# A change to a kernel

A Trainium2 kernel in raw Bass. Each change is traced through the code before it is run; then its result is given, and at the end why.

## The inputs

From the reference program:

~~~python
D_MODEL = 1024
BATCH = 1
SEQ = 256
DEPTH = 2
GRID_W = 64
CTX_LEN = 256
EPS = 1e-6
CONV_DIM = 512
CONV_WIDTH = 31
MLSTM_HEADS = 4
MLSTM_QK = 64
MLSTM_V = 128
MLSTM_CHUNK = 64
AB_SIZES = (CONV_DIM, CONV_DIM, MLSTM_HEADS * MLSTM_QK, MLSTM_HEADS * MLSTM_QK,
            MLSTM_HEADS * MLSTM_V, MLSTM_HEADS * MLSTM_V, 4 * MLSTM_HEADS)
AB_IN = sum(AB_SIZES)
AB_OUT = CONV_DIM + MLSTM_HEADS * MLSTM_V
MLA_HEADS = 16
MLA_Q_LORA = 512
MLA_KV_LORA = 256
MLA_NOPE = 64
MLA_ROPE = 32
MLA_V = 64
MLA_QK = MLA_NOPE + MLA_ROPE
MLA_IN = MLA_Q_LORA + MLA_KV_LORA + MLA_ROPE
ROPE_BASE = 10000.0
ATTN_BLOCK = 128
FFN_DIM = 2816
FFN_CONV_WIDTH = 3
HEAD_DIM = 64
ROPE_THETA = 10000.0
SWA_HEADS = 16
SWA_KV_HEADS = 4
SWA_WINDOW = 128
SWA_BLOCK = 128
SWA_Q = SWA_HEADS * HEAD_DIM
SWA_KV = SWA_KV_HEADS * HEAD_DIM
SWA_IN = SWA_Q + 2 * SWA_KV
NSA_HEADS = 16
NSA_KV_HEADS = 4
CMP_LEN = 32
CMP_STRIDE = 16
CMP_HIDDEN = 256
SEL_BLOCK = 64
SEL_TOPN = 16
NSA_WINDOW = 512
def setup_inputs(seed=0):
    out = dict(first_inputs(seed))
    for name, value in second_inputs(seed + 1).items():
        if name != "x":
            out[name + "_2"] = value
    return out
def setup_inputs(seed=0):
    import zlib
    import numpy as np
    out = dict(_drawn_inputs(seed))
    spreads = {}
    factors = {'ab_conv_b': 6.993,
     'ab_ln_b': 8.0,
     'ab_head_gain': 3.324,
     'mla_q_norm': 7.595,
     'mla_kv_norm': 4.507,
     'mla_q_gain': 8.0,
     'mla_k_gain': 8.0,
     'ffn_conv_b': 6.928,
     'a_sinks_2': 22.32,
     'b_cmp_pos_k_2': 8.0,
     'b_cmp_pos_v_2': 3.825,
     'b_cmp_k_w1_2': 4.328,
     'b_cmp_k_w2_2': 3.83}
    for name, (base, spread) in spreads.items():
        noise = np.random.default_rng([zlib.crc32(name.encode()), seed]).standard_normal(out[name].shape)
        drawn = base * np.exp(spread * noise) if base else spread * noise
        out[name] = jnp.asarray(drawn.astype(out[name].dtype))
    for name, factor in factors.items():
        out[name] = (out[name] * factor).astype(out[name].dtype)
    return out
~~~

## The kernel

This version passes the check below. Parts that the changes do not touch are left out, as marked.

~~~python
import math
import numpy as np
import concourse.bass as bass
from concourse import mybir
from concourse.alu_op_type import AluOpType as ALU
F32 = mybir.dt.float32
F32R = mybir.dt.float32r
BF16 = mybir.dt.bfloat16
U32 = mybir.dt.uint32
ACT = mybir.ActivationFunctionType
AX = mybir.AxisListType
P = 128
D = 1024
KD = D // P
T = 256
TT = T // P
NTOK = 2 * T
CONV, TAPS = 512, 31
PAD = (TAPS - 1) // 2
HEADS_M, QK_M, V_M = 4, 64, 128
# ... lines 21 to 30 left out
GROUPS = 4
WIDE = 512 * GROUPS
# ... lines 33 to 40 left out
SLOT = 2048
UNIT = KD * P
DUNIT = 256
UPS = SLOT // UNIT
DPS = SLOT // DUNIT
DQ = D // DUNIT
PLAN = [
    ("ada_first", 8), ("ab_gates", 1), ("mixer", 50), ("ab_out", 4),
    ("ffn0_up", FC), ("ffn0_down", FC * DQ // DPS),
    ("mla_kv", 2), ("mla_q", 2), ("mla_ukv", 2), ("mla_uq", 3), ("mla_out", 4),
    ("ffn1_up", FC), ("ffn1_down", FC * DQ // DPS),
    ("swa_in", 6), ("swa_out", 4),
    ("swiglu_up", F2), ("swiglu_down", F2 * DQ // DPS),
# ... lines 54 to 63 stand in the diff
for _name, _count in PLAN:
    BASE[_name] = NSLOT
    NSLOT += _count
TABLE = [
    ("c", 16), ("over1024", P), ("ident", P), ("ada_b", 96), ("eps6", 1), ("conv_w", 4 * TAPS), ("conv_b", 4), ("ln_g", 4), ("ln_b", 4),
    ("head_gain", 4), ("gate_b", 1), ("q_norm", 4), ("kv_norm", 2), ("q_gain", QK_MLA),
# ... lines 70 to 85 left out
ARENA = 21280
def program(nc, stream, table, x_in, out, upto=None):
    ctx_sems = {}
    def sem(name):
        if name not in ctx_sems:
            ctx_sems[name] = nc.alloc_semaphore(name)
        return ctx_sems[name]
# ... lines 93 to 97 left out
    mods = nc.alloc_sbuf_tensor("mods", [P, 2, 48, 2], F32)
# ... lines 99 to 102 left out
    arena = nc.alloc_sbuf_tensor("arena", [P, ARENA], F32)
    arena_r = nc.alloc_sbuf_tensor_at("arena_r", [P, ARENA], F32R, offset=nc.sbuf_base - 4 * ARENA)
    ps = nc.alloc_psum_tensor("ps", [P, 8, 512], F32)
    def col(name):
        a, n = COL[name]
        if a >= NRES:
            return arena[:, ARENA - NTAB + a:ARENA - NTAB + a + n]
        return tab[:, a:a + n]
# ... lines 111 to 117 left out
    ident = col("ident")
# ... lines 119 to 124 left out
        def add(self, ins):
            ins.then_inc(self.sem, 1)
            self.n += 1
            return self.n
        def settle(self, n=None):
            self.eng.wait_ge(self.sem, self.n if n is None else n)
# ... lines 131 to 140 left out
    class Signals:
# ... lines 142 to 147 left out
        def __getitem__(self, key):
            return sem(f"{self.kind}_{key}")
        def wait(self, eng, key, n):
            eng.wait_ge(self[key], self.base[key] + n)
# ... lines 152 to 155 left out
    def ada_read(eng, n):
        eng.wait_ge(slot_read, BASE["mixer"] + MIXER.index(("ada", n)) + 1)
# ... lines 158 to 162 left out
    ring_of_cuts, cuts = [], {}
    class Cut:
# ... lines 165 to 179 left out
        def lead(self, act, g):
            if g >= self.nu:
                return
            n = slot_at(self.stage, g // UPS)
            act.eng.wait_ge(weights_ready[n % NS], 16 * (n // NS + 1))
            if g >= self.buffers:
                self.G.wait(act.eng, "product", g - self.buffers + 1)
            elif self.prev:
                self.prev.G.wait(act.eng, "product", self.prev.nu - self.buffers + g + 1)
            elif g == 0 and self.G.base["product"]:
                self.G.wait(act.eng, "product", 0)
            nc.scalar.activation(self.w_lead[:, self.buffer(g)], units(ring[:, n % NS, :])[:, g % UPS], ACT.Copy)\
              .then_inc(self.G["lead"], 1)
        def rest(self, dve, g):
            if g >= self.nu:
                return
            n = slot_at(self.stage, g // UPS)
            self.G.wait(dve.eng, "lead", g + 1)
            nc.vector.tensor_tensor(self.w_rest[:, self.buffer(g)], units(ring[:, n % NS, :])[:, g % UPS],
                                    self.w_lead[:, self.buffer(g)].bitcast(F32), ALU.subtract)\
              .then_inc(slot_read if g % UPS == UPS - 1 else self.G["rest"], 1)
        def input_lead(self, act, k, src):
            nc.scalar.activation(self.x_lead[:, k, :], src, ACT.Copy).then_inc(self.G["x_lead"], 1)
        def input_rest(self, dve, k, src):
            self.G.wait(dve.eng, "x_lead", k + 1)
            nc.vector.tensor_tensor(self.x_rest[:, k, :], src, self.x_lead[:, k, :].bitcast(F32), ALU.subtract)\
              .then_inc(self.G["x_rest"], 1)
        def unit(self, pe, g, dst, t0=0):
            if g % UPS == UPS - 1:
                pe.eng.wait_ge(slot_read, slot_at(self.stage, g // UPS) + 1)
            else:
                assert pe.slots.n == slot_at(self.stage, g // UPS)
                pe.slots.n += 1
                self.G.wait(pe.eng, "rest", g // UPS + 1)
# ... lines 214 to 240 left out
        def halves(self, pe, g):
            if g % UPS == UPS - 1:
                pe.eng.wait_ge(slot_read, slot_at(self.stage, g // UPS) + 1)
            else:
                assert pe.slots.n == slot_at(self.stage, g // UPS)
                pe.slots.n += 1
                self.G.wait(pe.eng, "rest", g // UPS + 1)
# ... lines 248 to 258 left out
    def hold(n, bank):
        for _ in range(n):
            nc.tensor.matmul(ps[:, bank, 0:T], col("over1024"), tab[:, 0:T], start=True, stop=True)
# ... lines 262 to 268 left out
    def start():
        def scalar(act):
            act.eng.wait_ge(sem("table_first"), 16)
            act.eng.wait_ge(sem("silu_c_zeroed"), 1)
            nc.scalar.activation(silu_c[:, :, 0:2], col("c").rearrange("p (k s) -> p k s", k=KD),
                                 ACT.Silu).then_inc(sem("silu_c_ready"), 1)
# ... lines 275 to 282 left out
            pe.eng.wait_ge(sem("table_first"), 16)
        def gpsimd(pool):
# ... lines 285 to 296 stand in the diff
            mm = nc.tensor.matmul(ps[32 * g:32 * g + 32, bank, :], silu_c[:, k, :], w[:, g, :],
                                  start=(k == 0), stop=(k == KD - 1))
        mm.then_inc(slot_read, 1)
    def ada_turn(pe, row, cols, turned):
        for j in range(4):
            mm = nc.tensor.transpose(cols(j), h[0:ROWS, row, j * P:(j + 1) * P], ident[0:ROWS, 0:ROWS])
        mm.then_inc(turned, 1)
    def ada_row_out(act, row, bank, signal):
        nc.scalar.activation(h[0:ROWS, row, :], ps[0:ROWS, bank, :], ACT.Copy).then_inc(signal, 1)
    def ada_vectors(dve, n, cols, taken):
# ... lines 307 to 309 left out
        nc.vector.tensor_tensor(mods[:, layer, lo:lo + BLOCKS, :].rearrange("p (g j) s -> p g j s", g=GROUPS), cols,
                                b.to_broadcast([P, GROUPS, BLOCKS // GROUPS, 2]), ALU.add).then_inc(taken, 1)
# ... lines 312 to 316 left out
    def later_product(pe, n):
# ... lines 318 to 320 left out
        elif k == 0:
            pe.eng.wait_ge(sem("ada_row"), m + 1)
        ada_product(pe, k, 7)
    def later_turn(pe, m):
        pe.eng.wait_ge(sem("ada_row"), m + 2)
        if m:
            pe.eng.wait_ge(sem("ada_taken"), m + 1)
# ... lines 328 to 339 stand in the diff
            .rearrange("p j (g c) -> p g j c", g=GROUPS)[:, :, :, 30:32]
        ada_vectors(dve, m + 1, cols, sem("ada_taken"))
    def first_row_out(act):
        slots_read(act.eng, "ada_first", KD)
        ada_row_out(act, 4, 0, sem("ada_row"))
    def ada_first(norm_products, norm_squares, norm_scaling):
        def tensor(pe):
# ... lines 347 to 350 left out
            pe.eng.wait_ge(sem("ada_row"), 1)
            ada_turn(pe, 4, lambda j: ps[:, 7, j * P:j * P + ROWS], sem("ada_turned"))
# ... lines 353 to 355 left out
        def vector(dve):
            norm_scaling(dve)
            dve.eng.wait_ge(sem("ada_turned"), 1)
            cols = ps[:, 7, :].rearrange("p (j g c) -> p g j c", j=4, g=GROUPS)[:, :, :, 0:2]
            ada_vectors(dve, 0, cols, sem("ada_taken"))
        return dict(name="ada_first", tensor=tensor, scalar=scalar, vector=vector)
    def modulate(name, layer, c0, shift, after, bank, feeds=None, weights={}, meanwhile=None, alone=False, held=0):
        W = NTOK - c0
        G = Signals("norm", name, square=KD, added=0 if alone else 5, var=KD if alone else 3, std=1, scaled=KD, h=KD * (2 if c0 == 0 else 1))
        segs = [(0, 0), (T, 1)] if c0 == 0 else [(T, 1)]
        sq, std, rstd, tmp = carve(4 * W, W, W, KD * W)
        sq = sq.rearrange("p (k t) -> p k t", k=4)
        tmp = tmp.rearrange("p (k t) -> p k t", k=KD)
        made = Progress()
        def squares(act, n):
            for k in made.up_to("square", n):
                after(act.eng, k + 1)
                if k >= 4:
                    G.wait(act.eng, "var" if alone else "added", k - 3)
                nc.scalar.activation(sq[:, home(k), :], x[:, k, c0:NTOK], ACT.Square).then_inc(G["square"], 1)
        def home(k):
            return k % 4 if alone or k == 0 else 1 + (k - 1) % 3
        def adds(dve, n):
            for k in made.up_to("add", min(n, 6)):
                if k and not alone:
                    G.wait(dve.eng, "square", k + 1)
# ... lines 382 to 385 left out
        def sums(pe, n):
            for k in made.up_to("sum", n):
                if alone or k >= 6:
                    G.wait(pe.eng, "square", k + 1)
# ... lines 390 to 393 left out
                nc.tensor.matmul(ps[:, bank, 0:W], col("over1024"), sq[:, 0 if k == 5 and not alone else home(k), :],
                                 start=(k == (0 if alone else 5)), stop=(k == KD - 1)).then_inc(G["var"], 1)
        def scalar(act):
            squares(act, KD)
            G.wait(act.eng, "var", KD if alone else 3)
            nc.scalar.activation(std, ps[:, bank, 0:W], ACT.Sqrt, bias=col("eps6")).then_inc(G["std"], 1)
# ... lines 400 to 409 left out
            for k in range(KD):
                G.wait(act.eng, "scaled", k + 1)
                for t0, s in segs:
                    nc.scalar.activation(h[:, k, t0:t0 + T], tmp[:, k, t0 - c0:t0 - c0 + T], ACT.Identity,
                                         scale=mods[:, layer, (shift + 1) * 8 + k, s:s + 1],
                                         bias=mods[:, layer, shift * 8 + k, s:s + 1])\
# ... lines 416 to 423 left out
        def vector(dve):
            adds(dve, KD)
            G.wait(dve.eng, "std", 1)
# ... lines 427 to 429 left out
            for k in range(KD):
                nc.vector.tensor_tensor(tmp[:, k, :], x[:, k, c0:NTOK], rstd, ALU.mult)\
                  .then_inc(G["scaled"], 1)
# ... lines 433 to 443 left out
    def mixer0():
        UW = T + 2 * PAD
        (u0, u, qk, v1, sig_o, gi, lfs, cum, rows, mx, neg, zero, gcol, ecol, dg, dec, hs, tmp) = carve(
            4 * 2 * UW, 4 * NTOK, 4 * NTOK, 4 * HEADS_M * (V_M + 1), 4 * NTOK, NTOK, NTOK, NTOK, NTOK,
            NTOK, NTOK, NTOK, 4 * P, 32, 4 * P, 2 * 4 * NTOK // 2 * 1, 4 * NTOK, 4 * NTOK)
# ... lines 449 to 452 left out
        sig_o = sig_o.rearrange("p (b t) -> p b t", b=4)
# ... lines 454 to 456 left out
        decs = [a.rearrange("p (j t) -> p j t", j=4) for a in (dec, parts_f[:, 0:4 * NTOK])]
        hs = hs.rearrange("p (t h v) -> p t h v", t=4, h=HEADS_M)
        tmp4 = tmp.rearrange("p (t h v) -> p t h v", t=4, h=HEADS_M)
        sg = tmp.rearrange("p (b t) -> p b t", b=4)
# ... lines 461 to 466 stand in the diff
               1: {0: [(2, 4)], 1: [(0, 1), (2, 4)], 2: [], 3: [(2, 3)]}}
        sources = {d: {t: [j for j in range(4) if any(a <= t < b for a, b in spans[d][j])]
                       for t in range(4)} for d in (0, 1)}
        name = "mix0"
        C = Cut(name, "ab", NTOK, 20)
        N = Signals("norm", name + "_conv", mean=1, square=4, var=1, centred=4, std=1, scaled=4)
        def tensor(pe):
# ... lines 474 to 478 left out
                    mm.then_inc(slot_read, 1)
            C.opening(pe, [(ps[:, 0, :], 0), (ps[:, 1, :], 0)], gates)
# ... lines 481 to 488 stand in the diff
                    eng.wait_ge(sem("conv_in_ready"), b - 1)
                for c in range(2):
# ... lines 491 to 531 left out
            def row(i):
# ... lines 533 to 536 left out
                nc.tensor.matmul(ps[:, 4, :], ident[rr, 64 * d + hd:64 * d + hd + 1].to_broadcast([HEADS_M, P]),
                                 neg[rr, :], start=True, stop=True).then_inc(sem("m_row_done"), 1)
            eng.wait_ge(sem("m_sig_o_ready"), 4)
            eng.wait_ge(sem("m_gcol_ready"), 1)
            row(0)
# ... lines 542 to 555 stand in the diff
                    for n, j in enumerate(src):
                        c = (t % 2) * 256
                        mm = nc.tensor.matmul(ps[:, 5 + t // 2, c:c + V_M + 1], decs[i % 2][:, j, t * P:(t + 1) * P],
                                              v1[:, j, hd, :], start=(n == 0), stop=(n == len(src) - 1))
# ... lines 560 to 580 stand in the diff
            warm(act, ACT.Sigmoid)
            eng.wait_ge(sem("table_ready"), 16)
            for b in range(4):
# ... lines 584 to 589 left out
            nc.scalar.activation(gi, ps[:, 4, :], ACT.Identity, bias=col("gate_b")).then_inc(sem("gates_taken"), 1)
            eng.wait_ge(sem("gates_taken"), 1)
            act.add(nc.scalar.activation(lfs, gi, ACT.Abs))
            act.settle()
            act.add(nc.scalar.activation(rows, lfs, ACT.Exp, scale=-1.0))
# ... lines 595 to 607 stand in the diff
                nc.scalar.activation(v1[:, t, :, 0:V_M], ps[:, bank, :].rearrange("p (h v) -> p h v", h=HEADS_M),
# ... lines 609 to 616 stand in the diff
            nc.scalar.activation(gcol[:, :, :], ps[:, 3, :].rearrange("p (t r) -> p t r", t=4), ACT.Copy)\
              .then_inc(sem("m_gcol_ready"), 1)
            eng.wait_ge(sem("m_gcol_ready"), 1)
            for d in range(2):
                ins = nc.scalar.activation(ecol[:, :, d, :], gcol[:, :, 32 + 64 * d:32 + 64 * d + HEADS_M], ACT.Exp)
            ins.then_inc(sem("m_ecol_ready"), 1)
            for i in range(2 * HEADS_M):
# ... lines 624 to 629 left out
                for j in range(4):
                    bias = gcol[:, j, 64 * d + hd:64 * d + hd + 1]
                    for a, b in off[d][j]:
                        nc.scalar.activation(dec[:, j, a * P:b * P], ps[:, 4, a * P:b * P], ACT.Exp, bias=bias)
                for j in range(4):
                    ins = nc.scalar.activation(dec[:, j, j * P:(j + 1) * P], dg[:, j, :], ACT.Exp,
                                               bias=gcol[:, j, 64 * d + hd:64 * d + hd + 1])
                ins.then_inc(sem("m_decay_ready"), 1)
                if d == 0 and hd:
                    squares_of(act, hd - 1)
# ... lines 640 to 665 stand in the diff
                act.add(nc.scalar.activation(squared, hs[:, t, hd, :], ACT.Square,
                                             accum_out=small[:, HEADS_M * t + hd:HEADS_M * t + hd + 1]))
# ... lines 668 to 674 left out
        def vector(dve):
# ... lines 676 to 685 left out
            last, made = [0] * 4, [0] * 4
# ... lines 687 to 748 left out
            for g in range(8 + C.buffers, 20):
                C.rest(dve, g)
                piece = pieces.pop(0) if pieces else None
                if piece:
# ... lines 753 to 759 stand in the diff
                nc.vector.tensor_tensor(dg[:, :, :], ps[:, 4, :].rearrange("p (j t) -> p j t", j=4),
                                        sm[:, d:d + 1, :].to_broadcast([P, 4, P]), ALU.add)\
                  .then_inc(sem("m_diag_ready"), 1)
            diagonal(0)
            for i in range(2 * HEADS_M):
# ... lines 765 to 772 left out
                                                      ps[:, j, a * P:b * P], ALU.mult)
                ins.then_inc(sem("m_weights_ready"), 1)
# ... lines 775 to 782 stand in the diff
                o = ps[:, 5:7, :].rearrange("p a (b c) -> p (a b) c", b=2)
                sc = small[:, 32:36].rearrange("p (t o) -> p t o", o=1)
                sc2 = small[:, 36:40].rearrange("p (t o) -> p t o", o=1)
                dve.add(nc.vector.tensor_scalar(sc, o[:, :, V_M:V_M + 1], -1.0, None, ALU.mult))
                dve.settle()
                dve.add(nc.vector.tensor_tensor(sc, o[:, :, V_M:V_M + 1], sc, ALU.max))
# ... lines 789 to 793 left out
                dst = hs if d == 0 else tmp4
                nc.vector.tensor_tensor(dst[:, :, hd, :], o[:, :, 0:V_M], sc2.to_broadcast([P, 4, V_M]), ALU.mult)\
                  .then_inc(sem("m_h_taken"), 1)
                if d == 1:
                    eng.wait_ge(sem("m_h_taken"), i + 1)
# ... lines 799 to 830 stand in the diff
        W = NTOK - c0
        src = h if src is None else src
        C = Cut(name, plan, W, KD)
# ... lines 834 to 839 left out
        B = C.buffers
        late = name == "mix0_out"
        begun = HEADS_M if late else 0
        def scalar(act):
# ... lines 844 to 850 left out
            for m in range(KD):
                norms[then]["act"](act, m)
                if m + B < KD:
                    C.lead(act, m + B)
                elif nxt and m < KD - 1:
                    cuts[nxt].lead(act, m + B - KD)
# ... lines 857 to 864 stand in the diff
                norms[then]["dve"](dve, m)
                if m + B < KD:
                    C.rest(dve, m + B)
                elif nxt and m < KD - 1:
                    cuts[nxt].rest(dve, m + B - KD)
# ... lines 870 to 881 left out
    def ffn(name, nblk, c0, conv, layer, gate, then=None, nxt=None):
        W = NTOK - c0
# ... lines 884 to 888 left out
        C = Cut(name, f"{name}_up", W, NU + ND)
# ... lines 890 to 999 left out
    def attention(name, steps, shape, scores, blocks_of, av, out_copy, factors, exp_scale, before, at, side=None, nxt=None):
# ... lines 1001 to 1044 left out
        def early(s):
# ... lines 1046 to 1051 left out
        def scalar(act):
            for s in range(steps + 4):
# ... lines 1054 to 1058 left out
                if s < steps:
# ... lines 1060 to 1063 left out
                    for e in range(2):
                        for r in range(nseg):
                            c = e * nseg + r
                            ins = nc.scalar.activation(p[:, s % 2, e, r * W:(r + 1) * W],
                                                       ps[:, bank(s, e), r * W:(r + 1) * W], ACT.Exp,
                                                       scale=exp_scale, bias=st[:, s % 2, 4 + c:5 + c],
# ... lines 1070 to 1081 left out
        def vector(dve):
# ... lines 1083 to 1099 left out
            def scaled(n):
# ... lines 1101 to 1111 left out
                nc.vector.tensor_tensor(v, v, rec.rearrange("p (e r o) -> p e r o", e=2, o=1)
                                        .to_broadcast([P, 2, nseg, W]), ALU.mult).then_inc(G["probs"], 1)
# ... lines 1114 to 1133 left out
    def mla_proj():
# ... lines 1135 to 1153 left out
        S = lambda s: sem(f"mla_{s}")
        KVR = KVL + ROPE
        def tensor(pe):
# ... lines 1157 to 1178 left out
            def products(n):
                kind, t = tiles[n]
                if n:
                    eng.wait_ge(S("taken"), sum(took[:n]))
# ... lines 1183 to 1232 left out
        def chunk_done(eng, n, c):
            kind, t = tiles[n]
# ... lines 1235 to 1243 left out
        def turned_out(n, c, on_act):
            kind, t = tiles[n]
# ... lines 1246 to 1249 left out
            if on_act:
                nc.scalar.activation(dst, src, ACT.Identity, scale=gain).then_inc(S("turned_act"), 1)
            else:
                nc.vector.tensor_scalar(dst, src, gain, None, ALU.mult).then_inc(S("turned_dve"), 1)
        def scalar(act):
# ... lines 1255 to 1274 left out
            def fill(n):
                kind, t = tiles[n]
# ... lines 1277 to 1294 left out
            def square(n):
                kind, t = tiles[n]
                if n:
                    eng.wait_ge(S("ss"), n)
                if kind == "k":
                    eng.wait_ge(S("tile"), n + 1)
                    eng.wait_ge(S("taken"), sum(took[:n]) + 2)
                else:
                    eng.wait_ge(S("taken"), sum(took[:n + 1]))
                nc.scalar.activation(sq[:, :, :], tile2[:, n % 2], ACT.Square).then_inc(S("sq"), 1)
            eng.wait_ge(S("kr"), 1)
            fill(0)
            for n in range(len(tiles)):
                eng.wait_ge(S("ss"), n + 1)
                nc.scalar.activation(st[:, 16:32], st[:, 0:16], ACT.Sqrt, scale=1.0 / QK_MLA, bias=col("eps6"))\
                  .then_inc(S("rms"), 1)
# ... lines 1311 to 1315 left out
        def vector(dve):
# ... lines 1317 to 1343 left out
            for n, (kind, t) in enumerate(tiles):
# ... lines 1345 to 1347 left out
                eng.wait_ge(S("rms"), n + 1)
# ... lines 1349 to 1394 left out
    def layer_norm(name, after, which, banks, feeds=None, alone=False, held=0):
        G = Signals("norm", name, added=0 if alone else 5, mean=1, square=KD, var=1, centred=KD, std=1, scaled=KD, x=KD)
        sq, cen, std, rstd = carve(KD * T, KD * T, T, T)
        sq = sq.rearrange("p (k t) -> p k t", k=KD)
        cen = cen.rearrange("p (k t) -> p k t", k=KD)
        made = Progress()
# ... lines 1401 to 1408 left out
        def means(pe, n):
            for k in made.up_to("mean", n):
# ... lines 1411 to 1419 left out
                if k == KD - 1:
                    mm.then_inc(G["mean"], 1)
        def tensor(pe):
            means(pe, KD)
            for k in range(KD):
                G.wait(pe.eng, "square", k + 1)
                mm = nc.tensor.matmul(ps[:, banks[1], 0:T], col("over1024"), sq[:, k, :], start=(k == 0), stop=(k == KD - 1))
            mm.then_inc(G["var"], 1)
            hold(held, banks[0])
        def vector(dve):
            adds(dve, KD)
            after(dve.eng, KD)
            G.wait(dve.eng, "mean", 1)
            for k in range(KD):
                nc.vector.tensor_tensor(cen[:, k, :], x[:, k, T:NTOK], ps[:, banks[0], 0:T], ALU.subtract)\
                  .then_inc(G["centred"], 1)
            G.wait(dve.eng, "std", 1)
            dve.add(nc.vector.reciprocal(rstd, std))
            dve.settle()
            G.wait(dve.eng, "square", KD)
            for k in range(KD):
                nc.vector.tensor_tensor(cen[:, k, :], cen[:, k, :], rstd, ALU.mult).then_inc(G["scaled"], 1)
# ... lines 1442 to 1448 left out
        def scalar(act):
# ... lines 1450 to 1461 left out
            for k in range(KD):
                G.wait(act.eng, "scaled", k + 1)
                nc.scalar.activation(x[:, k, T:NTOK], cen[:, k, :], ACT.Identity, scale=g[:, which, k:k + 1],
                                     bias=b[:, which, k:k + 1]).then_inc(G["x"], 1)
# ... lines 1466 to 1471 left out
    def rotations(name, jobs, tb, copied):
# ... lines 1473 to 1477 left out
        def tensor(pe, n):
            kind, src = jobs[n][0:2]
# ... lines 1480 to 1495 left out
        def vector(dve, n):
            kind, src, dst = jobs[n]
# ... lines 1498 to 1516 left out
        def scalar(act, n):
            kind, _, dst = jobs[n]
# ... lines 1519 to 1529 left out
        def rest(dve, n):
            kind, _, dst = jobs[n]
            if kind not in ("q", "k"):
                return
            R.wait(dve.eng, "lead", heads.index(n) + 1)
            t = pair(tb[:, n % 2, 2])
            if kind == "q":
                ins = nc.vector.tensor_tensor(dst[1], t, dst[0].bitcast(F32), ALU.subtract)
            else:
                for e in range(2):
                    rows = slice(64 * e, 64 * e + 64)
                    ins = nc.vector.tensor_tensor(dst[2 * e + 1][rows], t[rows], dst[2 * e][rows].bitcast(F32),
                                                  ALU.subtract)
            ins.then_inc(R["rest"], 1)
# ... lines 1544 to 1584 left out
        C = Cut(name, "swa_in", T, 10)
        def copied(eng, n):
            H.wait(eng, "copied", 2 if n < 2 else 2 * (n - 1) + 2)
        turn, rotate, lead, rest, rotated = rotations("swa_rot", jobs, tb, copied)
# ... lines 1589 to 1673 left out
    def nsa():
# ... lines 1675 to 1683 left out
        NB = KV2 * NCMP
# ... lines 1685 to 1696 left out
        hg = parts_f[0:NB, 1920:1920 + 512].rearrange("p (n c) -> p n c", n=2)
# ... lines 1698 to 1703 left out
        S = lambda s: sem(f"nsa_{s}")
        H = Signals("heads", name, copied=16, v=TT, zeroed=3)
        C = Cut(name, "nsa_in", T, 16)
# ... lines 1707 to 1716 left out
        turn, rotate, lead, rest, rotated = rotations("nsa_rot", jobs, tb, copied)
# ... lines 1718 to 1770 left out
        def scalar(act):
# ... lines 1772 to 1782 left out
            for t in range(TT):
                nc.scalar.activation(v[:, t, :, :, :].rearrange("p n g (o c) -> p (n g) o c", o=2),
                                     ps[:, t, :].rearrange("p (a o c) -> p a o c", a=2 * KV2, o=1)
                                     .to_broadcast([P, 2 * KV2, 2, HD]), ACT.Copy).then_inc(H["v"], 1)
# ... lines 1787 to 1791 left out
            for n in range(2):
                slots_read(eng, "nsa_cmp", 2 * (n + 1))
                nc.scalar.activation(hg[:, n, :], ps[0:NB, n, 0:CMP_HID], ACT.Gelu_apprx_tanh).then_inc(S("gelu"), 1)
# ... lines 1795 to 1813 left out
            nc.scalar.activation(vcc.rearrange("p g (o c) -> p g o c", o=2),
                                 ps[:, 1, 0:KV2 * HD].rearrange("p (g o c) -> p g o c", g=KV2, o=1)
                                 .to_broadcast([P, KV2, 2, HD]), ACT.Copy).then_inc(S("vcc"), 1)
# ... lines 1817 to 1872 left out
        def scores(s, b):
            i = s // 2 % 2
            W = (i + 1) * P
# ... lines 1876 to 1922 left out
        def cmp_vector(dve, s, G):
# ... lines 1924 to 1927 left out
            if s == 0:
# ... lines 1929 to 1931 left out
                nc.vector.tensor_tensor(cs, s3, bc(cst[:, 0:32]), ALU.subtract).then_inc(S("cmp_less"), 1)
# ... lines 1933 to 1956 left out
        def cmp_scalar(act, s, G):
            if s == 0:
                act.eng.wait_ge(S("cmp_less"), 1)
                nc.scalar.activation(sc, sc, ACT.Exp, scale=HD ** -0.5).then_inc(S("cmp_exp"), 1)
# ... lines 1961 to 1974 left out
    def moe():
# ... lines 1976 to 2014 left out
        S = lambda s: sem(f"moe_{s}")
# ... lines 2016 to 2057 left out
        def tensor(pe):
# ... lines 2059 to 2099 left out
            with eng.Fori(0, n) as r:
# ... lines 2101 to 2106 left out
                def hidden_turn(g):
# ... lines 2108 to 2110 left out
                    else:
                        eng.wait_ge(S("sum"), r * 4 + 4)
# ... lines 2113 to 2117 left out
                for g in range(NG):
# ... lines 2119 to 2133 left out
                    if g == 2:
                        eng.wait_ge(S("sg"), r + 1)
# ... lines 2136 to 2138 left out
                eng.wait_ge(S("sum"), r * 4 + 6)
# ... lines 2140 to 2154 left out
        def scalar(act):
# ... lines 2156 to 2177 left out
            with eng.Fori(0, n) as r:
                def lead(i):
                    b = i // 2 % RING
                    eng.wait_ge(arrived[b], r * (16 * NSL // RING) + 16 * (before_moe[b] + i // 2 // RING + 1))
                    eng.wait_ge(S("product"), r * NC + (i + 1))
                    nc.scalar.activation(w_lead[i % CUTS], buffers[b][:, (i % 2) * UNIT:(i % 2 + 1) * UNIT],
                                         ACT.Copy).then_inc(S("lead"), 1)
# ... lines 2185 to 2192 left out
                for g in range(NG):
# ... lines 2194 to 2198 left out
                    nc.scalar.activation(t1[:, g % 2, :], ps[:, 2 * (g % 2), :], ACT.Silu).then_inc(S("silu"), 1)
# ... lines 2200 to 2220 left out
        def vector(dve):
# ... lines 2222 to 2229 left out
            nc.vector.tensor_tensor(sm[:, 0:2], mx8[:, :, 1], mx8[:, :, 0], ALU.subtract).then_inc(S("diff"), 1)
# ... lines 2231 to 2286 left out
            for m in range(2):
                nc.vector.tensor_scalar(x[:, 4 * m:4 * m + 4, 0:T], x[:, 4 * m:4 * m + 4, T:NTOK], ALPHA, None,
                                        ALU.mult).then_inc(S("sum"), 1)
            nc.vector.memset(gcol, 0.0)
            nc.vector.memset(GT[:, :].bitcast(F32), 0.0).then_inc(S("GT"), 1)
            for t in range(TT):
                eng.wait_ge(S("tok_lead"), t + 1)
                nc.vector.tensor_tensor(tok_rest[:, t, :, :],
                                        ps[:, 2 + 2 * t:4 + 2 * t, :].rearrange("p a (k c) -> p (a k) c", c=P),
                                        tok_lead[:, t, :, :].bitcast(F32), ALU.subtract).then_inc(S("tok_rest"), 1)
# ... lines 2297 to 2307 left out
            def sums(r):
                eng.wait_ge(S("sum"), r * 4 + 2)
                for j in range(4):
                    eng.wait_ge(S("spread"), r * 4 + (j + 1))
                    acc = x[:, 2 * j:2 * j + 2, 0:T]
                    nc.vector.tensor_tensor(acc, ps[:, (6, 7, 4, 5)[j], :].rearrange("p (m t) -> p m t", m=2), acc,
                                            ALU.add).then_inc(S("sum"), 1)
# ... lines 2315 to 2317 left out
            with eng.Fori(0, n) as r:
                def rest(i):
                    eng.wait_ge(S("lead"), r * NC + (i + 1))
                    nc.vector.tensor_tensor(w_rest[i % CUTS],
                                            buffers[i // 2 % RING][:, (i % 2) * UNIT:(i % 2 + 1) * UNIT],
                                            w_lead[i % CUTS].bitcast(F32), ALU.subtract)\
                      .then_inc(slot_read if i % 2 else S("rest"), 1)
# ... lines 2325 to 2336 left out
                ins.then_inc(S("sg"), 1)
# ... lines 2338 to 2363 left out
            eng.wait_ge(S("sum"), n * 4 + 6)
            for k in range(KD):
                nc.vector.tensor_copy(x[:, k, T:NTOK], x[:, k, 0:T]).then_inc(S("x"), 1)
        return dict(name="moe", tensor=tensor, scalar=scalar, vector=vector, sync=extra_slots)
    def add(*items):
        for s in items:
            stages.append(s)
# ... lines 2371 to 2377 stand in the diff
                     first_row_out, alone=True)
    norm0.pop("tensor")
    add(start(), ada_first(norms["mix0_mod"]["pe"], norms["mix0_mod"]["act"], norm0.pop("vector")))
    add(norm0, mixer0())
    add(out_proj("mix0_out", "ab_out", 0, mixer0_ready, 0, 2, then="ffn0_mod", nxt="ffn0_up"))
# ... lines 2383 to 2414 left out
    with nc.Block() as block:
        @block.sync
        def _(sp):
# ... lines 2418 to 2421 left out
            sp.dma_start(arena[:, ARENA - NTAB + NRES:ARENA], table[:, NRES:NTAB]).then_inc(sem("start_masks_in"), 16)
# ... lines 2423 to 2436 left out
            sp.dma_start(out, x[:, :, T:NTOK] if upto is None else x[:, :, :]).then_inc(out_stored, 16)
# ... lines 2438 to 2450 left out
def blocks(w):
    k, m = w.shape[0] // P, w.shape[1] // P
    return w.reshape(k, P, m, P).transpose(2, 1, 0, 3).reshape(m, P, k * P)
# ... lines 2454 to 2469 left out
def weight_stream(i):
    ab = i["ab_w_in"][0]
    cuts = np.cumsum([0, 512, 512, 256, 256, 512, 512, 16])
# ... lines 2473 to 2484 left out
    ada = [rows_of(i["ada_w"][layer][:, WIDE * c:WIDE * (c + 1)], 1) for layer in range(2) for c in range(6 * D // WIDE)]
    ab_slots = np.concatenate([slots_of(u) for u in (pairs(a, g), blocks(q), blocks(k), rows_of(v, 4), blocks(o))])
    ada_slots = np.concatenate(ada[1:])
    parts = {
# ... lines 2489 to 2495 stand in the diff
        "mla_ukv": [np.concatenate([rows_of(a[:, 512 * n:512 * n + 512], 2) for a in (uk, uv) for n in range(2)])],
        "mla_out": [blocks(i["mla_w_out"][0])],
        "swa_in": [blocks(sw[:, 1024:1280]), blocks(sw[:, 0:1024]), rows_of(sw[:, 1280:1536], 8)],
        "swa_out": [blocks(i["a_w_out_2"][0])],
# ... lines 2500 to 2621 left out
~~~

## The check

Each version is built for the chip and then run in the instruction-level simulator with its race detector on. The run must end, and the outputs must be finite and agree with the reference within bounds. A version can fail by a data race, a semaphore race, a deadlock, NaN or inf, wrong values, a read of memory that it has not written, or a refusal by the build. The simulator fills memory that was never written with NaN and refuses most reads of bytes that still belong to an earlier tile.

## Change 1, to the kernel above

~~~diff
--- before.py
+++ after.py
@@ -54,10 +54,12 @@
     ("nsa_in", 10), ("nsa_cmp", 4), ("nsa_out", 4),
     ("moe", NEXP * (F2 + F2 * DQ // DPS)),
 ]
-BETWEEN = 16
+GAPS = (3, 3, 2) * 3
+BETWEEN = sum(GAPS)
+AFTER = {_n + 1: range(sum(GAPS[:_n]), sum(GAPS[:_n + 1])) for _n in range(9)}
 MIXER = [("ab", 0)]
 for _n in range(1, 10):
-    MIXER += [("ab", _n)] + [("ada", _m) for _m in range(2 * _n - 2, min(2 * _n, BETWEEN))]
+    MIXER += [("ab", _n)] + [("ada", _m) for _m in AFTER[_n]]
 MIXER += [("ada", _m) for _m in range(BETWEEN, 40)]
 BASE = {}
 NSLOT = 0
@@ -285,12 +287,13 @@
             nc.gpsimd.memset(silu_c[:, :, :], 0.0).then_inc(sem("silu_c_zeroed"), 1)
         return dict(name="start", scalar=scalar, vector=vector, tensor=tensor, gpsimd=gpsimd)
     LATER = 2 * 6 * D // WIDE - 1
-    EACH = (LATER * KD - BETWEEN) // (2 * HEADS_M)
+    EACH = -(-(LATER * KD - BETWEEN) // (2 * HEADS_M - 2))
     ROWS = 32 * (GROUPS - 1) + 2
     def ended(i):
-        early = [i] if i < BETWEEN // KD else []
-        return early + [m for m in range(BETWEEN // KD, LATER)
+        return [m for m in range(BETWEEN // KD, LATER)
                         if BETWEEN + EACH * i <= KD * (m + 1) - 1 < BETWEEN + EACH * (i + 1)]
+    def turned_in(i):
+        return [m for m in range(LATER) if i == max([m] + [n for n in range(2 * HEADS_M) if m in ended(n)])]
     def ada_product(pe, k, bank):
         w = pe.slots.take().rearrange("p (g c) -> p g c", g=GROUPS)
         for g in range(GROUPS):
@@ -328,12 +331,12 @@
         def cols(j):
             at = 256 * (j % 2) + V_M + 1
             return ps[:, 5 + j // 2, at:at + ROWS]
-        ada_turn(pe, 4 + m % 2, cols, sem("ada_turned"))
+        ada_turn(pe, 4 + m % 3, cols, sem("ada_turned"))
     def later_row_out(act, m):
         ada_read(act.eng, KD * (m + 1) - 1)
-        if m >= 2:
-            act.eng.wait_ge(sem("ada_turned"), m)
-        ada_row_out(act, 4 + m % 2, 7, sem("ada_row"))
+        if m >= 3:
+            act.eng.wait_ge(sem("ada_turned"), m - 1)
+        ada_row_out(act, 4 + m % 3, 7, sem("ada_row"))
     def later_vectors(dve, m):
         dve.eng.wait_ge(sem("ada_turned"), m + 2)
         cols = ps[:, 5:7, :].rearrange("p a (b c) -> p (a b) c", b=2)[:, :, V_M + 1 - 30:V_M + 1 - 30 + P]\
@@ -461,6 +464,7 @@
         sm = col("m_mask").rearrange("p (d t) -> p d t", d=2)
         small = nc.alloc_sbuf_tensor("m_small", [P, 64], F32)
         squared = h[:, 0, 0:V_M]
+        squared_u = arena[:, 0:4 * NTOK].rearrange("p (b t) -> p b t", b=4)
         spans = {0: {0: [(0, 4)], 1: [(1, 4)], 2: [(2, 4)], 3: [(3, 4)]},
                  1: {0: [(0, 1), (2, 4)], 1: [(0, 4)], 2: [(2, 3)], 3: [(2, 4)]}}
         off = {0: {0: [(1, 4)], 1: [(2, 4)], 2: [(3, 4)], 3: []},
@@ -481,8 +485,7 @@
             def between(g):
                 if g % UPS == 0:
                     eng.wait_ge(slot_read, slot_at("ab", g // UPS) + 1)
-                    for kind, n in MIXER[MIXER.index(("ab", g // UPS)) + 1:MIXER.index(("ab", g // UPS + 1))
-                                         if g // UPS < 9 else 0]:
+                    for n in AFTER[g // UPS]:
                         later_product(pe, n)
             for b in range(1, 4):
                 if b >= 2:
@@ -542,14 +545,26 @@
             scores(0)
             for i in range(2 * HEADS_M):
                 hd, d = i // 2, i % 2
-                for n in range(BETWEEN + EACH * i, BETWEEN + EACH * (i + 1)):
+                for n in range(BETWEEN + EACH * i, min(BETWEEN + EACH * (i + 1), LATER * KD)):
                     later_product(pe, n)
                 if i + 1 < 2 * HEADS_M:
                     row(i + 1)
+                if i == 2 * HEADS_M - 2:
+                    eng.wait_ge(sem("ada_row"), LATER + 1)
+                    eng.wait_ge(sem("conv_done"), 1)
+                    for b in range(4):
+                        mm = nc.tensor.matmul(ps[:, 7, :], col("over512"), u[:, b, :], start=(b == 0), stop=(b == 3))
+                    mm.then_inc(N["mean"], 1)
+                if i == 2 * HEADS_M - 1:
+                    N.wait(eng, "centred", 4)
+                    for b in range(4):
+                        N.wait(eng, "square", b + 1)
+                        mm = nc.tensor.matmul(ps[:, 7, :], col("over512"), squared_u[:, b, :], start=(b == 0), stop=(b == 3))
+                    mm.then_inc(N["var"], 1)
                 eng.wait_ge(sem("m_weights_ready"), i + 1)
                 if i:
                     eng.wait_ge(sem("m_h_taken"), i)
-                for m in ended(i):
+                for m in turned_in(i):
                     later_turn(pe, m)
                 for t in range(4):
                     src = sources[d][t]
@@ -560,21 +575,13 @@
                 mm.then_inc(sem("m_h_done"), 1)
                 if d == 1 and hd + 1 < HEADS_M:
                     scores(hd + 1)
+            hold(12, 7)
             eng.wait_ge(sem("m_h_taken"), 2 * HEADS_M)
-            eng.wait_ge(sem("conv_done"), 1)
-            for b in range(4):
-                mm = nc.tensor.matmul(ps[:, 7, :], col("over512"), u[:, b, :], start=(b == 0), stop=(b == 3))
-            mm.then_inc(N["mean"], 1)
-            eng.wait_ge(sem("m_hs_ready"), 1)
             for hd in range(HEADS_M):
+                eng.wait_ge(sem("m_hs_ready"), hd + 1)
                 for t in range(4):
-                    mm = nc.tensor.transpose(ps[:, hd, t * P:(t + 1) * P], hs[:, t, hd, :], ident)
+                    mm = nc.tensor.transpose(ps[:, 2 + hd, t * P:(t + 1) * P], hs[:, t, hd, :], ident)
                 mm.then_inc(sem("m_hT_done"), 1)
-            for b in range(4):
-                N.wait(eng, "square", b + 1)
-                mm = nc.tensor.matmul(ps[:, 4, :], col("over512"), sg[:, b, :], start=(b == 0), stop=(b == 3))
-            mm.then_inc(N["var"], 1)
-            hold(18, 7)
             eng.wait_ge(sem("mods1_ready"), 2)
         def scalar(act):
             eng = act.eng
@@ -595,13 +602,15 @@
             act.settle()
             nc.scalar.activation(lfs, rows, ACT.Ln, bias=1.0).then_inc(sem("m_ln_ready"), 1)
             for n, bank in enumerate((5, 6, 0, 1)):
+                if n == 0:
+                    later_row_out(act, 0)
                 C.lead(act, 8 + n + C.buffers)
-                if n == 1:
-                    later_row_out(act, 0)
                 C.done(eng, 8 + n + 1)
                 nc.scalar.activation(qk[:, n, :], ps[:, bank, :], ACT.Copy,
                                      scale=(1.0 if n < 2 else QK_M ** -0.5)).then_inc(sem("m_qk_ready"), 1)
             for j in range(12, 16):
+                if j == 14:
+                    later_row_out(act, 1)
                 C.lead(act, j + C.buffers)
             C.done(eng, 16)
             for t, bank in enumerate((2, 3, 5, 6)):
@@ -609,8 +618,8 @@
                                      ACT.Copy).then_inc(sem("m_v_ready"), 1)
             for n, bank in enumerate((0, 1, 4, 2)):
                 C.lead(act, 16 + n + C.buffers)
-                if n == 1:
-                    later_row_out(act, 1)
+                if n == 3:
+                    later_row_out(act, 2)
                 C.done(eng, 16 + n + 1)
                 nc.scalar.activation(sig_o[:, n, :], ps[:, bank, :], ACT.Sigmoid).then_inc(sem("m_sig_o_ready"), 1)
             eng.wait_ge(sem("m_cols_done"), 1)
@@ -640,26 +649,28 @@
                 for m in ended(i):
                     if m >= BETWEEN // KD:
                         later_row_out(act, m)
+                if i == 2 * HEADS_M - 2:
+                    for g in range(2):
+                        cuts["ab_out"].lead(act, g)
+                    for b in range(4):
+                        N.wait(eng, "centred", b + 1)
+                        nc.scalar.activation(squared_u[:, b, :], u[:, b, :], ACT.Square).then_inc(N["square"], 1)
             warm(act, ACT.Sqrt)
+            N.wait(eng, "var", 1)
+            nc.scalar.activation(gi, ps[:, 7, :], ACT.Sqrt, bias=col("eps6")).then_inc(N["std"], 1)
             squares_of(act, HEADS_M - 1)
             act.settle()
             nc.scalar.activation(small[:, 16:32], small[:, 0:16], ACT.Sqrt, scale=1.0 / V_M, bias=col("eps6"))\
               .then_inc(sem("m_rms_ready"), 1)
-            for b in range(4):
-                N.wait(eng, "centred", b + 1)
-                nc.scalar.activation(sg[:, b, :], u[:, b, :], ACT.Square).then_inc(N["square"], 1)
-            cuts["ab_out"].lead(act, 0)
-            N.wait(eng, "var", 1)
-            nc.scalar.activation(gi, ps[:, 4, :], ACT.Sqrt, bias=col("eps6")).then_inc(N["std"], 1)
             warm(act, ACT.Silu)
-            for hd in range(HEADS_M):
-                eng.wait_ge(sem("mix0_cat_h"), hd + 1)
-                cuts["ab_out"].input_lead(act, hd, h[:, hd, :])
-            for b in range(4):
-                N.wait(eng, "scaled", b + 1)
-                nc.scalar.activation(h[:, 4 + b, :], u[:, b, :], ACT.Silu, scale=col("ln_g")[:, b:b + 1],
-                                     bias=col("ln_b")[:, b:b + 1]).then_inc(sem("mix0_cat"), 1)
-            cuts["ab_out"].lead(act, 1)
+            for b in range(5):
+                if b < 4:
+                    N.wait(eng, "scaled", b + 1)
+                    nc.scalar.activation(h[:, b, :], u[:, b, :], ACT.Silu, scale=col("ln_g")[:, b:b + 1],
+                                         bias=col("ln_b")[:, b:b + 1]).then_inc(sem("mix0_cat"), 1)
+                if b:
+                    eng.wait_ge(sem("mix0_cat"), b)
+                    cuts["ab_out"].input_lead(act, b - 1, h[:, b - 1, :])
         def squares_of(act, hd):
             act.eng.wait_ge(sem("m_head_ready"), hd + 1)
             for t in range(4):
@@ -753,7 +764,7 @@
                     piece()
                 taps(3 if piece else 6)
             taps(6)
-            each = -(-(4 * TAPS - sum(made)) // (4 * HEADS_M - 3))
+            each = -(-(4 * TAPS - sum(made)) // (4 * HEADS_M - 4))
             def diagonal(i):
                 d = i % 2
                 eng.wait_ge(sem("m_row_done"), i + 1)
@@ -775,8 +786,22 @@
                 if i + 1 < 2 * HEADS_M:
                     diagonal(i + 1)
                 taps(each)
+                if i == 2 * HEADS_M - 3:
+                    assert sum(made) == 4 * TAPS
+                    dve.settle()
+                    nc.vector.tensor_copy(small[:, 60:61], u[:, 3, 0:1]).then_inc(sem("conv_done"), 1)
+                if i == 2 * HEADS_M - 2:
+                    N.wait(eng, "mean", 1)
+                    for b in range(4):
+                        nc.vector.tensor_tensor(u[:, b, :], u[:, b, :], ps[:, 7, :], ALU.subtract)\
+                          .then_inc(N["centred"], 1)
+                    for g in range(2):
+                        cuts["ab_out"].rest(dve, g)
+                if i == 2 * HEADS_M - 1:
+                    N.wait(eng, "std", 1)
+                    dve.add(nc.vector.reciprocal(lfs, gi))
                 eng.wait_ge(sem("m_h_done"), i + 1)
-                for m in ended(i):
+                for m in turned_in(i):
                     later_vectors(dve, m)
                 if i == 0:
                     eng.wait_ge(sem("m_ecol_ready"), 1)
@@ -799,32 +824,23 @@
                     nc.vector.tensor_tensor(hs[:, :, hd, :], hs[:, :, hd, :], tmp4[:, :, hd, :], ALU.add)\
                       .then_inc(sem("m_head_ready"), 1)
             dve.settle()
-            nc.vector.tensor_copy(small[:, 60:61], u[:, 3, 0:1]).then_inc(sem("conv_done"), 1)
+            N.wait(eng, "square", 4)
+            for b in range(4):
+                nc.vector.tensor_tensor(u[:, b, :], u[:, b, :], lfs, ALU.mult).then_inc(N["scaled"], 1)
             eng.wait_ge(sem("mods0_ready"), 2)
             eng.wait_ge(sem("mods1_ready"), 2)
             eng.wait_ge(sem("m_rms_ready"), 1)
             dve.add(nc.vector.reciprocal(small[:, 0:16], small[:, 16:32]))
             dve.settle()
-            hg = hs.rearrange("p t h v -> p (t h) v")
-            nc.vector.tensor_tensor(hg, hg, small[:, 0:16].rearrange("p (g o) -> p g o", o=1).to_broadcast([P, 16, V_M]),
-                                    ALU.mult).then_inc(sem("m_hs_ready"), 1)
-            N.wait(eng, "mean", 1)
-            for b in range(4):
-                nc.vector.tensor_tensor(u[:, b, :], u[:, b, :], ps[:, 7, :], ALU.subtract)\
-                  .then_inc(N["centred"], 1)
+            rms = small[:, 0:16].rearrange("p (t h) -> p t h", t=4)
             for hd in range(HEADS_M):
-                eng.wait_ge(sem("m_hT_done"), hd + 1)
-                nc.vector.scalar_tensor_tensor(h[:, hd, :], ps[:, hd, :], col("head_gain")[:, hd:hd + 1],
-                                               sig_o[:, hd, :], ALU.mult, ALU.mult).then_inc(sem("mix0_cat_h"), 1)
-            N.wait(eng, "std", 1)
-            dve.add(nc.vector.reciprocal(lfs, gi))
-            dve.settle()
-            N.wait(eng, "square", 4)
-            for b in range(4):
-                nc.vector.tensor_tensor(u[:, b, :], u[:, b, :], lfs, ALU.mult).then_inc(N["scaled"], 1)
-            cuts["ab_out"].rest(dve, 0)
-            for hd in range(HEADS_M):
-                cuts["ab_out"].input_rest(dve, hd, h[:, hd, :])
+                nc.vector.tensor_tensor(hs[:, :, hd, :], hs[:, :, hd, :], rms[:, :, hd:hd + 1].to_broadcast([P, 4, V_M]),
+                                        ALU.mult).then_inc(sem("m_hs_ready"), 1)
+            for n in range(4):
+                cuts["ab_out"].input_rest(dve, n, h[:, n, :])
+                eng.wait_ge(sem("m_hT_done"), n + 1)
+                nc.vector.scalar_tensor_tensor(h[:, 4 + n, :], ps[:, 2 + n, :], col("head_gain")[:, n:n + 1],
+                                               sig_o[:, n, :], ALU.mult, ALU.mult).then_inc(sem("mix0_cat_h"), 1)
         return dict(name=name, tensor=tensor, scalar=scalar, vector=vector, gpsimd=gpsimd)
     def out_proj(name, plan, c0, ready, layer=None, gate=None, src=None, then=None, nxt=None):
         G = Signals("residual", name, x=KD)
@@ -857,8 +873,6 @@
         def vector(dve):
             for k in range(begun, KD):
                 C.input_rest(dve, k, src[:, k, c0:NTOK])
-                if late and k == begun:
-                    C.rest(dve, B - 1)
             for m in range(KD):
                 C.done(dve.eng, m + 1)
                 residual(m, ps[:, m % 6, 0:W], c0, layer, gate, G["x"])
@@ -2371,7 +2385,7 @@
     def done(name, key):
         return lambda eng, n=None: signals[name].wait(eng, key, KD if n is None else n)
     def mixer0_ready(eng, k):
-        eng.wait_ge(sem("mix0_cat"), k - HEADS_M + 1)
+        eng.wait_ge(sem("mix0_cat_h"), k - HEADS_M + 1)
     def moe_ready(eng, n):
         eng.wait_ge(sem("moe_x"), n)
     norm0 = modulate("mix0_mod", 0, 0, 0, lambda eng, n: eng.wait_ge(x_ready, 16), 6, "ab", {1: 0, 4: 1},
@@ -2489,7 +2503,7 @@
         "ada_first": ada[0:1],
         "ab_gates": [np.concatenate([blocks(gp), np.zeros((1, P, UNIT), ab.dtype)])],
         "mixer": [np.stack([dict(ab=ab_slots, ada=ada_slots)[kind][n] for kind, n in MIXER])],
-        "ab_out": [blocks(np.concatenate([i["ab_w_out"][0][CONV:], i["ab_w_out"][0][0:CONV]]))],
+        "ab_out": [blocks(i["ab_w_out"][0])],
         "mla_kv": [padded(rows_of(mi[:, QL:], 4))],
         "mla_q": [rows_of(mi[:, 0:QL], 4)],
         "mla_uq": [rows_of(uq[:, 512 * n:512 * n + 512], 4) for n in range(3)],
~~~

### Trace

1. Hunks in order.
 - PLAN/MIXER: GAPS (3,3,2)*3, so BETWEEN goes from 16 to 24; AFTER maps slots 1..9 to ada indices.
 - EACH, `ended`, new `turned_in`.
 - Row slots of `h` go from 4 + m % 2 to 4 + m % 3; the turn wait moves to m - 1.
 - `squared_u` aliases arena columns 0 to 2047.
 - tensor: `between` uses AFTER; the mean and var matmuls move into the head loop on bank 7; hs transposes go to banks 2 to 5; `hold(12, 7)`.
 - scalar: `later_row_out` 0, 1, 2 are replaced; ab_out leads 0 and 1, the squares and std move; the concatenation order swaps.
 - vector: `each`, `conv_done`, centring, `rest` 0 and 1, reciprocal, scaled, hs, cat.
 - out_proj drops `C.rest(dve, B - 1)`; `mixer0_ready` moves to mix0_cat_h; the ab_out weights are unpermuted.

2. Schedule numbers. D = 1024, WIDE = 2048, so LATER = 2*6*1024/2048 - 1 = 5 and LATER*KD = 40. Mixer slots: 10 ab + 40 ada = 50, matching PLAN. AFTER[1] = 0..2, [2] = 3..5, [3] = 6..7, [4] = 8..10, [5] = 11..13, [6] = 14..15, [7] = 16..18, [8] = 19..21, [9] = 22..23. `between(g)` uses AFTER[g // UPS], with UPS = 2048/1024 = 2. For g // UPS = 0 AFTER has no key, so a call with g = 0 would raise KeyError. Before, `MIXER.index(("ab", 0)) + 1` to `index(("ab", 1))` gave an empty list. Is `between(0)` called? The callers are left out; `("ab", 0)` at `g % UPS == 0` waits slot_read for slot_at("ab", g // UPS) + 1. A call after unit g that waits for the slot's consumption fits g = 2..., with the wait for slot g // UPS being met only by the rest of unit 2*slot+1. The old text guards `g // UPS < 9 else 0`, so g = 18 is reached. A call at g = 0 is not shown.

3. EACH = ceil(16/6) = 3. Head i consumes 24+3i to min(27+3i, 40): i = 0..4 give 24..38, i = 5 gives 39, i = 6 and 7 are empty. `ended`: m from 3; m = 3 ends at 31, in i = 2 (30..32); m = 4 ends at 39, in i = 5. `turned_in`: m = 0 at 0, 1 at 1, 2 at 2; m = 3 at max(3, 2) = 3; m = 4 at max(4, 5) = 5. Each head turns at most one m, so the gap columns of banks 5 and 6 hold one transpose.

4. Does the row buffer get overwritten early? Row m + 3 writes 4 + m % 3 after ada_turned reaches m + 2 (for new m' = m + 3, wait m' - 1). ada_first adds 1, and turn m makes the count m + 2. So m = 3 waits 2, meaning turn 0 done, whose slot 4 is reused. m = 4 waits 3, turn 1 done, slot 5. Row 0 in slot 4 follows ada_first's row 4, turned at count 1; m < 3 has no `ada_turned` wait itself. The same held for m = 0 before; `gates_taken` and earlier waits stand between. The rows are h[0:98, 4..6, :]; `squared` is h[:, 0, 0:128]. Row 6 is new: h rows are modulated inputs of the mixer, last read by C.input_rest and, after it, the gates products. It is written at n == 3 in the sig_o loop, by which time the inputs are long split. No conflict there.

5. Could row-out order deadlock? Product k = 0 of m ≥ 1 waits `ada_row` ≥ m + 1, i.e. row m - 1 copied. Product 8 (AFTER[4], after ab slot 4, unit 8 or 9) needs row 0. ACT performs row 0 before `C.lead(8 + B)`. Row 0 needs product 7, in AFTER[3], after slot 3 (units 6, 7) on PE, which needs leads to unit 7 only; leads 8.. are issued ahead. So PE reaches it. Product 16 (AFTER[7], slot 7, units 14 and 15) needs row 1. ACT does row 1 at j == 14 before lead 14 + B; row 1 needs product 15, in AFTER[6] after slot 6 (units 12, 13). Leads through 13 + B are already made. Can PE reach unit 13 though ACT has not yet evacuated v banks? v destinations for units 12..15 share banks 2, 3, 5, 6. Before the change ACT likewise issued leads 12..15 before v copies; qk copies are finished by then.

 Row 2 at n == 3 in sig_o: it needs product 23, in AFTER[9], after unit 18 or 19. `between(g)` waits slot_read for slot_at("ab", g // UPS) + 1, slot 9, which is incremented by `rest` of unit 19 (g % UPS == 1). Lead 19 is long issued (C.lead(16 + n + B) with n ≤ 3 covers past 19, or is a no-op). So `rest` 19 needs lead 19 and possibly buffers. PE then does 18, `between(18)` = 22, 23, then 19. Unit 19 goes into bank 2, whose v occupant was copied earlier. Closed.
 Product 24 (i = 0) needs ada_row ≥ 4, row 2 copied at n == 3 before the head loop. Product 32 (i = 2, 30..32, m = 4, k = 0) needs ada_row ≥ 5, row 3. Row 3 is done by ACT in head i = 2 after its decay, and requires product 31, in the same PE loop at i = 2 before 32. ACT's head-2 decay needs `row(2)`, issued at PE's i = 1, and `m_diag_ready` 3, made by `diagonal(2)` in DVE head 1. DVE head 1 then goes on to m_h_done. So PE waiting at 32 lacks only ACT head 2, whose inputs come before. But ACT's own head-2 waits, such as the decay buffers (decs has two), would need m_h_done 1, earlier on PE. Row 3 also waits ada_turned 2, from PE i = 0. Closed.

6. Mean at i = 6: PE waits ada_row ≥ 6, row 4, which ACT makes at i = 5 needing product 39, at PE i = 5. That orders bank 7 after row 4's read. PE waits `conv_done`, made by DVE at i = 5 after `taps(each)`, before DVE waits m_h_done 6. PE at i = 6 has already issued AV 5. Is row 4's ACT head 5 blocked? It needs row(5), issued at i = 4. Fine. Does `sum(made) == 4*TAPS` hold at i = 5? each = ceil(rest/12) over i = 0..5 gives 6*each in six calls. `taps(each)` may mean each per block or per tap; with 4*HEADS_M - 4 = 12 and the old divisor 13 = 4*4 - 3, `diagonal`-side calls left out in the head body, or a further call in lines 789 to 793, would supply the second call per head. Old: 8 heads, 13 calls; two per head gives 16, 13 = 6*2 + 1. At i = 5 the call shown comes before the later calls of head 5, so two per head gives 5*2 + 1 = 11 or, with two earlier, 12. Lines 765 to 772 may hold another `taps`; two before the assert per head gives exactly 12. The definition is left out.

7. Var at i = 7: PE waits centred 4, made by DVE at i = 6 after mean, before m_h_done 7. ACT squares follow head 6 with centred waits; ab_out leads 0 and 1 precede them. `lead` g = 0, 1 wait for weights and prev product counts. DVE rest 0 and 1 wait leads. DVE at i = 6 needs ACT leads, which need only earlier products. But ACT head 6's decay precedes; DVE `diagonal(7)` is already issued. Var overwrites bank 7 while DVE centring reads it? `centred` 4 covers that. Then ACT's decay for head 7 comes after the squares, and PE at i = 7 waits squares 4 before `m_weights_ready` 8: no cycle. DVE at i = 7 waits `std` 1 before `m_h_done` 8. ACT emits `std` after `warm(Sqrt)`, with var from PE i = 7 ahead of AV 7. DVE weights 8 were issued earlier in iteration 7, before the taps. ACT's `squares_of(2)` lies under `d == 0 and hd`, at i = 6, needing m_head_ready 3 (DVE i = 5). That closes; `squares_of(3)` now sits after std, needing i = 7 of DVE, which needs std first. Closed.

8. `squared_u` bytes: the arena start is u0's first 2048 of 4*2*286 = 2288 columns if carve starts at 0. u0 is the conv input, last read by the taps. ACT writes after `centred`, which follows `mean`, which follows `conv_done`, after `dve.settle()`. If taps also run on Pool, `made` is DVE's own count. Is `gi` free? ACT wrote it for gates, last read early; `lfs` likewise.

9. Tail. `hold(12, 7)` writes bank 7 after var, while ACT reads bank 7 for `std`: hold is issued after AV 7 without waiting `std`. PE waited `m_weights_ready` 8 and `m_h_taken` 7; DVE's weights 8 precede its `std` wait, and m_h_taken 7 is from iteration 6. So no printed wait on PE between var and hold covers `std`. ACT: squares, then head 7 decay (feeds weights 8), then `warm`, then `std` reading ps[:, 7, :]. Since weights 8 only need ACT's head-7 decay, PE can do AV 7 (a handful of matmuls) and hold while ACT still reads bank 7 or has not begun. Hold writes ps[:, 7, 0:256] with start=True: a write after read with nothing ordering it, bank 7 shared. Does any line close it? `m_h_taken` 8 would (DVE after reciprocal(gi)), but it stands after the hold: `hold(12, 7)` then `eng.wait_ge(sem("m_h_taken"), 2 * HEADS_M)`. `turned_in(7)` is empty, and scores are skipped as hd + 1 = 4. The Trainium skill's PSUM page makes a TensorE write and a ScalarE read of one bank and quadrant a collision unless a semaphore separates them. Not closed. The old hold(18, 7) followed var in bank 4, and waited on square, hence centred, so bank 7 was free.

10. Other places. Transposes into banks 2 to 5 follow m_h_taken 8 and m_hs_ready; bank 5's AV reads are covered. `input_rest` on h[:, 0..3] waits x_lead, which waits mix0_cat. hs scaled per head with 4*t + h indexing matches small's `HEADS_M * t + hd`.

11. Forecast: the unordered write of bank 7 by `hold` against the `std` Sqrt read exists on every schedule, since no wait chain joins them, so a race detector should name it first. The left-out `between` callers and `taps` count are lesser doubts.

Verdict before the run: it fails with a data race (chance of passing: 10 in 100).

### Result

The version failed with a data race.

~~~text
PsumBankConflict: PSUM bank conflict (core 0): PE WRITE(ps) and the earlier Activation READ(ps) both use PSUM bank 7, partitions 0-31, and nothing orders them: the earlier instruction is Activation instruction #164 and engine PE is only synchronized with Activation instructions through #162.
Prior Instruction I-11817 : ACT Activation wait:S[norm_var]>=9 out=[dt.float32@arena_set+10496:[[21280, 128], [1, 512]]] in=[dt.float32@ps_set+3584:[[4096, 128], [1, 512]], dt.float32@tab_set+368:[[3818, 128], [1, 1]], 1, 0] func=ActivationFunctionType.Sqrt  update:S[norm_std]++1
Current Instruction I-1653 :  PE Matmult out=[dt.float32@ps_set+3584:[[4096, 128], [1, 256]]] in=[dt.float32@tab_set:[[3818, 128], [1, 256]], dt.float32@tab_set+16:[[3818, 128], [1, 128]]] start_tensor_calc=True stop_tensor_calc=True tile_size=(128, 128) tile_position=(0, 0) 
~~~

## Trying a fix

Step 9 found it. `Prior Instruction I-11817` is the `std` Sqrt on bank 7 (`S[norm_var]>=9`); `Current Instruction I-1653`, 256 columns wide, fits `hold(12, 7)`. PE's ordering ends at Activation #162, short of #164. The hold needs a wait for `std`; its place can stay.

~~~diff
--- before.py
+++ after.py
@@ -576,4 +576,5 @@
                 if d == 1 and hd + 1 < HEADS_M:
                     scores(hd + 1)
+            N.wait(eng, "std", 1)
             hold(12, 7)
             eng.wait_ge(sem("m_h_taken"), 2 * HEADS_M)
~~~

The Sqrt itself increments `std`, so PE's wait puts its read before every matmul of the hold. The Sqrt needs `var`, which PE signals earlier in head 7, so no cycle arises; the later `m_h_taken` wait already implied it through DVE. The transposes use banks 2 to 5, whose readers are covered by waits. What remains is a second fault, behind the first, in the left-out `taps` or tail lines. Chance of passing: 83 in 100.

The patched version passed the check.

The run confirms that waiting for `std` before the hold cures the fault; the patched version was not run on a chip. The second fault that the try left open did not show in that run. The wait orders the reported pair. The twelve filler matmuls now cannot start until the Sqrt has read bank 7. The rest of the change stays, and the printed lines show no other place to mend.

## Why change 1 failed

The deciding rule is that a PE write and a ScalarE read of one bank and quadrant need ordering; it is in the message and in the Trainium skill's PSUM page.

Before the change var went to bank 4, and the hold in bank 7 followed the `square` waits, hence `centred`.

By that page the fault is real on a chip too: where the two overlap, `PSUM_COLLISION` is raised and the read returns wrong data. A hold landing first would replace columns 0 to 255 of var (not run).

The trace in hindsight. Step 9 decided it, and it holds: it named the unordered pair, and the wait that stands too late.

Step 2 on `between` and step 6 on the `taps` count rested on left-out lines. The program was built without a KeyError and the `made` assert held, so both doubts close. Step 8's condition that carve starts at 0 is also settled: `gi` at 10496 equals 2288 + 2048 + 2048 + 2064 + 2048. The patched version keeps all these lines.

To carry over. When an accumulation is moved into a PSUM bank that a later matmul also writes, fillers included, check that a wait, direct or through other engines, puts the read of the new result before that matmul; a wait that stands after the matmul does not order it.
